# A change to a kernel

A Trainium2 kernel in raw Bass. Each change is traced through the code before it is run; then its result is given, and at the end why.

## The inputs

From the reference program:

~~~python
D_MODEL = 2048
BATCH = 1
SEQ = 256
DEPTH = 1
DEC_BATCH = 8
DEC_SEQ = 4
PAST_LEN = 2048
PAGE_SIZE = 128
HG_HEADS = 16
HG_DK = 128
HG_DV = 128
HG_CHUNK = 32
GDN_QK_HEADS = 16
GDN_V_HEADS = 32
GDN_DK = 128
GDN_DV = 128
GDN_CHUNK = 64
CONV_W = 4
D_FF = 4 * D_MODEL
NORM_EPS = 1e-6
HG_W = HG_HEADS * HG_DK
HG_VW = HG_HEADS * HG_DV
GDN_QK_W = GDN_QK_HEADS * GDN_DK
GDN_V_W = GDN_V_HEADS * GDN_DV
CONV_CH = 2 * GDN_QK_W + GDN_V_W
GDN_SCALE = GDN_DK ** -0.5
IN_SPLITS = (HG_W, HG_W, HG_VW, HG_VW, GDN_QK_W, GDN_QK_W, GDN_V_W, GDN_V_W, GDN_V_HEADS, GDN_V_HEADS, D_MODEL, D_MODEL)
N_IN = 4 * HG_W + 2 * GDN_QK_W + 2 * GDN_V_W + 2 * GDN_V_HEADS + 2 * D_MODEL
kernel_name = "hybrid_hgrn2_gdn_decoder_step"
_drawn_inputs = setup_inputs
def setup_inputs(seed: int = 0) -> dict:
    key = jax.random.key(seed)
    ks = jax.random.split(key, 24)
    f32 = jnp.float32
    def nrm(k, shape, scale):
        return jax.random.normal(k, shape, f32) * scale
    dt = jnp.exp(jax.random.uniform(ks[14], (DEPTH, GDN_V_HEADS), f32, math.log(1e-3), math.log(1e-1)))
    return {
        "x_prompt": nrm(ks[0], (BATCH, SEQ, D_MODEL), 1.0),
        "x_sample": nrm(ks[1], (DEC_BATCH, DEC_SEQ, D_MODEL), 1.0),
        "state_hgrn": nrm(ks[2], (DEPTH, DEC_BATCH, HG_HEADS, HG_DK, HG_DV), 0.5),
        "state_gdn": nrm(ks[3], (DEPTH, DEC_BATCH, GDN_V_HEADS, GDN_DK, GDN_DV), 0.1),
        "cache_conv": nrm(ks[4], (DEPTH, DEC_BATCH, CONV_W - 1, CONV_CH), 1.0),
        "c_prompt": nrm(ks[5], (BATCH, D_MODEL), 1.0),
        "c_sample": nrm(ks[6], (DEC_BATCH, D_MODEL), 1.0),
        "lb_logits": nrm(ks[7], (DEPTH + 1, HG_W), 0.1),
        "w_ada": nrm(ks[8], (DEPTH, D_MODEL, 6 * D_MODEL), 0.5 * D_MODEL ** -0.5),
        "b_ada": nrm(ks[9], (DEPTH, 6 * D_MODEL), 0.02),
        "norm_g": 1.0 + nrm(ks[10], (DEPTH, 4, D_MODEL), 0.02),
        "w_in": nrm(ks[11], (DEPTH, D_MODEL, N_IN), D_MODEL ** -0.5),
        "conv_w": nrm(ks[12], (DEPTH, CONV_W, CONV_CH), CONV_W ** -0.5),
        "A_log": jnp.log(jax.random.uniform(ks[13], (DEPTH, GDN_V_HEADS), f32, 1.0, 16.0)),
        "dt_bias": dt + jnp.log(-jnp.expm1(-dt)),
        "hg_norm_g": 1.0 + nrm(ks[15], (DEPTH, HG_DV), 0.02),
        "gdn_norm_g": 1.0 + nrm(ks[16], (DEPTH, GDN_DV), 0.02),
        "w_out_hg": nrm(ks[17], (DEPTH, HG_VW, D_MODEL), HG_VW ** -0.5),
        "w_out_gdn": nrm(ks[18], (DEPTH, GDN_V_W, D_MODEL), GDN_V_W ** -0.5),
        "w_o": nrm(ks[19], (DEPTH, D_MODEL, D_MODEL), D_MODEL ** -0.5),
        "w_up": nrm(ks[20], (DEPTH, D_MODEL, D_FF), D_MODEL ** -0.5),
        "w_down": nrm(ks[21], (DEPTH, D_FF, D_MODEL), D_FF ** -0.5),
    }
def setup_inputs(seed=0):
    import zlib
    import numpy as np
    out = dict(_drawn_inputs(seed))
    spreads = {}
    factors = {}
    for name, (base, spread) in spreads.items():
        noise = np.random.default_rng([zlib.crc32(name.encode()), seed]).standard_normal(out[name].shape)
        drawn = base * np.exp(spread * noise) if base else spread * noise
        out[name] = jnp.asarray(drawn.astype(out[name].dtype))
    for name, factor in factors.items():
        out[name] = (out[name] * factor).astype(out[name].dtype)
    return out
~~~

## The kernel

This version passes the check below. Parts that the changes do not touch are left out, as marked.

~~~python
from contextlib import ExitStack
import concourse.bass as bass
from concourse import mybir
F32 = mybir.dt.float32
F32R = mybir.dt.float32r
ALU = mybir.AluOpType
ACT = mybir.ActivationFunctionType
TABLE_SET = "natural_log_exp_and_others"
P = 128
RAW = 8
SPLIT = 4
PK = 4
AHEAD = 3
EPS = 1e-6
SIGNALS = (
# ... lines 16 to 26 left out
    "g_qw g_sw g_qws g_vtt g_vns g_vx g_dss g_s0 g_sdec g_snew g_o g_osq g_oss g_ossln "
    "g_ors g_ohi g_olo g_zexp g_z g_stored g_stored_s "
    "t_den t_out t_stored0 t_stored1 t_in0 t_in1 t_s2 t_s3 m_hi m_lo w_sum w_ss w_ln w_rs w_h w_hsq "
    "w_xin w_clear w_t2 w_xturned b_lo b_hi y_turned y_out"
).split()
COUNTS_ON = {
    "lb_exp": "x_rs", "beta_exp": "x_rs", "soft_ln": "x_rs", "soft_den": "lb_diff", "bg_made": "lb_diff",
    "g_d": "h_turned", "g_kk": "h_ds", "g_y": "h_ss", "g_uts": "h_o", "g_qn": "h_qexp", "g_nln": "h_ln",
    "g_nrs": "h_gexp", "g_nsq": "h_tok", "g_nss": "h_qden", "g_sf": "h_qrec", "g_qpt": "h_sq", "g_ex": "h_ssln", "g_wcp": "h_rs", "g_ocp": "h_e",
    "g_cden": "h_gden", "g_crec": "h_grec", "g_zden": "h_fden",
# ... lines 37 to 45 stand in the diff
MIXED_BEFORE = (0, 2, 4, 6, 10, 12, 14, 16, 16)
MIXED_PIECES = 4 * MIXED_SLABS + 16
PRO_PIECES = (2, 3, 5, 6, 8, 9, 11, 12)
# ... lines 49 to 81 left out
def hybrid_layer(nc, x_prompt, x_sample, state_hgrn, state_gdn, cache_conv, c_prompt, c_sample, lb_logits,
# ... lines 83 to 85 left out
    TP, D = x_prompt.shape[1:]
    NB, TS = x_sample.shape[:2]
    NS = NB * TS
    T = TP + NS
    KT = D // P
    HH = state_hgrn.shape[2]
    GH = state_gdn.shape[2]
    GJ = GH // 2
    HC, GC = 32, 64
# ... lines 95 to 139 left out
        before = sum(16 * MIXED_BLOCKS for stage in MIXED if stage + KT <= slab)
        return At(slab, n, slabs, before, mixed)
    ADA_LOADS = 16 * ADA_BLOCKS
    with ExitStack() as ctx:
        def scoped(stack):
            def sb(name, shape, dt=F32):
                return stack.enter_context(nc.sbuf_tensor(name, shape, dt))
            return sb
        sb = scoped(ctx)
        sg = {n: ctx.enter_context(nc.semaphore(n)) for n in SIGNALS}
# ... lines 150 to 173 left out
        ident = sb("ident", [P, P])
        ones = sb("ones", [P, P])
        smask = sb("smask", [NS, NS])
        cm4 = sb("cm4", [P, NB])
# ... lines 178 to 180 left out
        m_str_s = sb("m_str_s", [NS, NS])
# ... lines 182 to 185 left out
        tab = sb("tab", [P, GH, 34])
        with ExitStack() as front:
            sb = scoped(front)
            hmask = sb("hmask", [P, P])
# ... lines 190 to 195 stand in the diff
            bgT = sb("bgT", [P, 3, 2 * GH])
            gx = sb("gx", [P, 2, 2, GH])
            gxs = sb("gxs", [NS, NB, GH])
            bgs = sb("bgs", [P, 576])
            bge = sb("bge", [P, 3, GH])
# ... lines 201 to 236 left out
        with ExitStack() as part:
# ... lines 238 to 241 left out
            gC = sb("g_C", [P, 4, T])
            gz = sb("g_z", [P, 2, T])
            gcc = sb("g_cc", [P, 4, P])
            gtail = sb("g_tail", [P, 4, 27])
            gtk = sb("g_tk", [P, 3, P])
# ... lines 247 to 253 stand in the diff
            gqpT = sb("g_qpT", [P, 2, TP])
            gGR = sb("g_GR", [P, 2, 2, 2, P])
# ... lines 256 to 267 left out
            gPU = sb("g_PU", [P, 4, P])
            gPUs = sb("g_PUs", [NS, 2, NS])
# ... lines 270 to 280 stand in the diff
            gn1 = sb("g_n1", [P, 2, T])
            gn2 = sb("g_n2", [P, 2, T])
            gsc = sb("g_sc", [P, 2, 25])
# ... lines 284 to 302 left out
        R = {b: ctx.enter_context(nc.psum_tensor(f"bank{b}", [P, 512], F32)) for b in range(2, 8)}
# ... lines 304 to 462 left out
        def _(pe):
            mm, turn = nc.tensor.matmul, nc.tensor.transpose
# ... lines 465 to 553 left out
            def bg_steps(s):
                if s == 10:
                    pe.wait_ge(sg["bg_made"], 3)
                    for a in range(3):
                        rows_ = P if a < 2 else NS
                        last = turn(R[4][0:rows_, 64 * a:64 * a + 64], bg[:, 0, a * P:a * P + rows_], ident[0:64, 0:64])
                    last.then_inc(sg["bg_turned"], 1)
                if s == 14:
                    pe.wait_ge(sg["bg_taken"], 1)
                    pe.wait_ge(sg["consts_made"], 2)
# ... lines 564 to 570 stand in the diff
            def hgrn_steps(s, n):
                if s == 0:
                    pe.wait_ge(sg["h_decayed"], n + 1)
                    pe.wait_ge(sg["h_decayed_p"], n + 1)
                    pe.wait_ge(sg["h_new"], 8 * n)
                    pe.wait_ge(sg["h_rs"], n)
                    for a in range(2):
                        turn(R[2][:, a * P:(a + 1) * P], hX[:, 3, a * P:(a + 1) * P], ident[:, :])
                        turn(R[2][:, (2 + a) * P:(3 + a) * P], hi_[:, a * P:(a + 1) * P], ident[:, :])
                    turn(R[3][:, 0:P], hk4[:, :, :].rearrange("p g t -> p (g t)"), ident[:, :])
# ... lines 581 to 584 left out
                if s == 8:
                    pe.wait_ge(sg["h_tok"], n + 1)
                    pe.wait_ge(sg["h_spread"], n + 1)
                    pe.wait_ge(sg["h_step"], 8 * n)
# ... lines 589 to 606 left out
                if s in (15, 16):
                    first, end = ((1, 5), (5, NHC))[s - 15]
                    pe.wait_ge(sg["h_step"], 8 * n + end - 1)
# ... lines 610 to 635 left out
            pe.wait_ge(sg["h_ohi"], HH)
# ... lines 637 to 639 left out
            def delta_first(s, j):
# ... lines 641 to 646 left out
                if s in (16, 24):
                    k = (s - 16) // 8
                    pe.wait_ge(sg["g_nsq"], EARLIER + 2 * j + k + 1)
                    pe.wait_ge(sg["g_qn"], EARLIER + 2 * j + k)
                    pe.wait_ge(sg["g_halo"], j + 1)
                    pe.wait_ge(sg["g_vt"], EARLIER + j)
                    mm(R[7][:, 0:T], ones[:, :], gns[:, 0, :], start=True, stop=True).then_inc(sg["g_nss"], 1)
                if s == 30:
                    pe.wait_ge(sg["g_qn"], EARLIER + 2 * j + 2)
# ... lines 656 to 658 left out
                    mm(R[4][0:NS, 0:2 * NS], gC[:, 1, TP:T], gC[:, 0:2, TP:T], start=True, stop=True).then_inc(sg["g_kk"], 1)
                if s == 31:
# ... lines 661 to 668 left out
                    mm(R[4][0:NS, 448:512], m_str_s[:, :], gGRs[:, 1].rearrange("p e s -> p (e s)"), start=True,
                       stop=True).then_inc(sg["g_d"], 1)
                if s == 42:
                    pe.wait_ge(sg["g_c"], 4 * (j + 1))
                    pe.wait_ge(sg["g_qn"], EARLIER + 2 * j + 2)
# ... lines 674 to 676 left out
                    pe.wait_ge(sg["g_st"], 4 * j)
                    for k in range(4):
# ... lines 679 to 685 stand in the diff
                    for k in range(4):
                        last = turn(R[7][0:27, k * P:(k + 1) * P], gtail[:, k, :], ident[:, :])
                    last.then_inc(sg["g_tail_turned"], 1)
            def delta_second(s, n, halos):
                if s == 1:
                    pe.wait_ge(sg["g_qp"], n + 1)
                    pe.wait_ge(sg["g_tokv"], EARLIER + n + 1)
# ... lines 693 to 711 left out
                if s in UT:
                    l = UT.index(s) + 1
# ... lines 714 to 719 stand in the diff
                        last = mm(R[2][:, p * P:(p + 1) * P], gT[:, p, :], gPU[:, p, :], start=True, stop=True)
                    if l == 1:
# ... lines 722 to 724 left out
                if s == 8:
                    pe.wait_ge(sg["g_unew"], 5 * n + 1)
                    pe.wait_ge(sg["g_tokd"], EARLIER + n + 1)
# ... lines 728 to 733 left out
                if s in (9, 10, 11, 12):
                    if s == 9:
                        pe.wait_ge(sg["g_qw"], n + 1)
                        pe.wait_ge(sg["g_s0"], 32 * (n + 1))
                    for i in range(*((0, 5), (5, 8), (8, 11), (11, 2 * NB))[s - 9]):
                        e, b = i // NB, i % NB
                        last = mm(R[4][:, 64 * e + 8 * b:64 * e + 8 * b + 8], gS0[:, e, b, :],
                                  gQW[:, e, b].rearrange("p k t -> p (k t)"), start=True, stop=True)
                    if s == 12:
                        last.then_inc(sg["g_sw"], 1)
# ... lines 744 to 750 stand in the diff
                    pe.wait_ge(sg["g_vx"], 2 * n + e + 1)
                    pe.wait_ge(sg["g_qws"], n + 1)
# ... lines 753 to 759 stand in the diff
                    pe.wait_ge(sg["g_unew"], 5 * n + 5)
                    pe.wait_ge(sg["g_tnew"], 4 * n + 4)
# ... lines 762 to 767 left out
                    last.then_inc(sg["g_w"], 1)
                if s in DS:
# ... lines 770 to 773 left out
                    a, col = c // 2, 2 * P * (c % 2)
# ... lines 775 to 778 left out
                if s in WS:
# ... lines 780 to 783 left out
                    rows_ = slice(0, GC if c == 2 else P)
# ... lines 785 to 789 left out
                if s == 37:
# ... lines 791 to 793 left out
                    pe.wait_ge(sg["g_vt"], EARLIER + n + 1)
# ... lines 795 to 887 left out
        def _(act):
# ... lines 889 to 914 left out
            for c in range(ADA_BLOCKS):
                for l in range(8):
# ... lines 917 to 926 left out
                    if (c, l) == (1, 4):
                        act.wait_ge(sg["pro_act"], 3)
                        f(xss[:, 1, :], xss[:, 0, :], ACT.Ln, scale=1.0 / D, bias=eps[:, :]).then_inc(sg["pro_act"], 1)
                        act.wait_ge(sg["pro_act"], 4)
                        f(xss[:, 2, :], xss[:, 1, :], ACT.Exp, scale=-0.5).then_inc(sg["x_rs"], 1)
                        act.wait_ge(sg["lb_diff"], 1)
                        f(lbx[:, 2:4, :], lbx[:, 0:2, :], ACT.Exp).then_inc(sg["lb_exp"], 1)
                    if c > 2 and c % 2 == 1 and l in (0, 2, 4, 6):
                        a_out(4 * (c // 2 - 1) + l // 2)
            def split_hi(at, k):
# ... lines 937 to 940 left out
                f(whi[:, s], raw[:, r], ACT.Copy).then_inc(sg["hi_made"], 1)
            def slab_done(at, k):
                act.wait_ge(sg["piece_used"], at.slab_end(k))
            def mod_out(at, k, q):
                if at.mixed and (k, q) == (MIXED_SLABS - 1, 2):
                    act.wait_ge(sg["piece_used"], at.pieces_before(at.piece(k, q)))
                    f(mod_rows[at.slab0][:, 0:AW], R[4][0:2 * NC, :], ACT.Copy).then_inc(sg["ada_rows"], 1)
# ... lines 948 to 964 left out
            def bg_steps(s):
                if s == 1:
                    slab_done(pos(S_BG), 0)
                    f(bg[0:GH, 1, :], acc[0][0:GH, 0:T], ACT.Exp, scale=-1.0).then_inc(sg["beta_exp"], 1)
                if s == 3:
                    act.wait_ge(sg["acc_free0"], 1)
                    f(bg[GH:2 * GH, 2, :], bg[GH:2 * GH, 1, :], ACT.Abs).then_inc(sg["soft_exp"], 1)
                    act.wait_ge(sg["soft_exp"], 1)
                    f(bg[GH:2 * GH, 3, :], bg[GH:2 * GH, 2, :], ACT.Exp, scale=-1.0)
                    f(bgc[GH:2 * GH, 2:3], bgc[GH:2 * GH, 1:2], ACT.Exp).then_inc(sg["soft_exp"], 1)
                if s == 5:
                    act.wait_ge(sg["soft_den"], 2)
                    f(bg[GH:2 * GH, 2, :], bg[GH:2 * GH, 4, :], ACT.Ln).then_inc(sg["soft_ln"], 1)
# ... lines 978 to 984 stand in the diff
                    f(bgs[:, 192:576], R[3][:, 0:384], ACT.Exp).then_inc(sg["chunk_exp"], 1)
            def sigmoid(buf, out, exp_done, log_done, result):
# ... lines 987 to 989 left out
                f(out, buf, ACT.Exp, scale=-1.0).then_inc(result, 1)
            def hgrn_own(at, s, i):
                if s == 8:
                    slab_done(at, 0)
                    act.wait_ge(sg[f"acc_free{at.bank(1)}"], at.drained(1))
                    f(he[:, :], acc[at.bank(0)][:, 0:T], ACT.Exp, scale=-1.0).then_inc(sg["h_qexp"], 1)
                    sigmoid(he[:, :], he[:, :], (sg["h_qexp"], i + 1), (sg["h_qden"], i + 1), sg["h_qrec"])
                if s == 16:
                    slab_done(at, 1)
                    act.wait_ge(sg[f"acc_free{at.bank(0)}"], at.drained(0) + 1)
                    f(he[:, :], acc[at.bank(1)][:, 0:T], ACT.Exp,
                      scale=-1.0).then_inc(sg[f"acc_free{at.bank(1)}"], 1)
# ... lines 1002 to 1006 left out
                if s == 22:
                    act.wait_ge(sg["h_diff"], i + 1)
                    act.wait_ge(sg["h_new"], 8 * i)
# ... lines 1010 to 1014 left out
                    f(hE[:, 3, :], hD[:, 1, :], ACT.Exp).then_inc(sg["h_e"], 1)
                if s == 24:
# ... lines 1017 to 1019 left out
                    f(hi_[:, :], acc[at.bank(2)][:, 0:T], ACT.Copy).then_inc(sg[f"acc_free{at.bank(2)}"], 1)
                if s == 32:
                    slab_done(at, 3)
                    act.wait_ge(sg["h_f"], i + 1)
                    f(he[:, :], acc[at.bank(3)][:, 0:T], ACT.Exp, scale=-1.0).then_inc(sg["h_gexp"], 1)
                    sigmoid(he[:, :], he[:, :], (sg["h_gexp"], i + 1), (sg["h_gden"], i + 1), sg["h_grec"])
            def hgrn_prev(s, n):
                if s == 1:
# ... lines 1028 to 1031 left out
                    f(hst[:, :, :], R[3][:, 0:2 * P].rearrange("p (k d) -> p k d", d=P), ACT.Copy).then_inc(sg["h_tok"], 1)
# ... lines 1033 to 1036 left out
                if s == 20:
                    act.wait_ge(sg["h_ss"], n + 1)
                    act.wait_ge(sg["h_t1"], n)
                    f(hse[:, :], R[4][:, 0:T], ACT.Ln, scale=1.0 / P, bias=eps[:, :]).then_inc(sg["h_ssln"], 1)
                    act.wait_ge(sg["h_ssln"], n + 1)
                    f(hrs[:, :], hse[:, :], ACT.Exp, scale=-0.5).then_inc(sg["h_rs"], 1)
                if s == 23:
                    act.wait_ge(sg["h_out"], n + 1)
                    f(ohi[:, n, :] if isinstance(n, int) else ohi[:, bass.ds(n, 1), :].squeeze(1), hof[:, :], ACT.Copy).then_inc(sg["h_ohi"], 1)
# ... lines 1046 to 1056 left out
            def gate(at, k, g, pairs):
                slab_done(at, k)
                act.wait_ge(sg["t_out"], atleast0(g - 1))
                f(pa[:, k % 2, :], acc[at.bank(k)][:, 0:T], ACT.Exp,
                  scale=-1.0).then_inc(sg[f"acc_free{at.bank(k)}"], 1)
# ... lines 1062 to 1081 left out
            def delta_own(at, s, j):
                if s == 5:
                    act.wait_ge(sg["g_tap"], 4 * j)
                    for k, (first, mul, size) in enumerate(((0, 1, 1), (GJ, 1, 1), (2 * GJ, 2, 2))):
                        src = taps[:, :, first + j * mul:first + j * mul + size] if isinstance(j, int) else \
                            taps[:, :, bass.ds(first + j * mul, size)]
# ... lines 1088 to 1093 stand in the diff
                    f(gGRs[:, :].rearrange("p k e s -> p (k e s)"), R[4][0:NS, 384:512], ACT.Exp).then_inc(sg["g_ex"], 1)
                if s in (8, 16, 24, 32):
# ... lines 1096 to 1099 left out
                    f(gU[:, k, 3:3 + TP], src[:, 0:TP], ACT.Copy)
                    f(sample_of(gU[:, k, :], TS)[:, :, 3:], src[:, TP:T].rearrange("p (b t) -> p b t", t=TS),
                      ACT.Copy).then_inc(sg[f"acc_free{at.bank(k)}"], 1)
                if s in (12, 20, 28, 36):
# ... lines 1104 to 1107 left out
                    f(gce[:, 0:CW], gca[:, 0:CW], ACT.Exp, scale=-1.0).then_inc(sg["g_cexp"], 1)
                    m = 4 * j + k + 1
                    sigmoid(gce[:, 0:CW], gce[:, 0:CW], (sg["g_cexp"], m), (sg["g_cden"], EARLIER + m), sg["g_crec"])
                if s in (14, 22):
# ... lines 1112 to 1114 left out
                    f(gns[:, 0, :], gC[:, k, :], ACT.Square).then_inc(sg["g_nsq"], 1)
                if s in (17, 25):
# ... lines 1117 to 1120 left out
                    f(R[7][:, 0:T], gns[:, 1, :], ACT.Exp, scale=-0.5).then_inc(sg["g_nrs"], 1)
                if s == 43:
                    act.wait_ge(sg["g_tail_turned"], j + 1)
                    act.wait_ge(sg["g_tail_stored"], 96 * j)
                    f(gto[:, :, :], R[7][0:27, :].rearrange("p (k d) -> p k d", d=P), ACT.Copy).then_inc(sg["g_tail_out"], 1)
                if s == 45:
# ... lines 1127 to 1130 left out
                    for a in range(3):
                        m = P if a < 2 else NS
# ... lines 1133 to 1138 stand in the diff
                    act.wait_ge(sg["g_c"], 4 * j + 4)
                    act.wait_ge(sg["g_z"], 2 * j + k)
                    f(gce[:, 0:T], acc[at.bank(4 + k)][:, 0:T], ACT.Exp, scale=-1.0).then_inc(sg["g_zexp"], 1)
                if s == 46:
                    sigmoid_z(2 * j + 1)
            def sigmoid_z(m):
                sigmoid(gce[:, 0:T], gce[:, 0:T], (sg["g_zexp"], m), (sg["g_zden"], EARLIER + m), sg["g_zrec"])
            VN = (22, *WS)
            def delta_prev(s, n, slot):
                if s == 1:
                    act.wait_ge(sg["g_qk_turned"], n + 1)
                    for e in range(2):
                        bank = (R[6], R[5])[e]
                        f(gqpT[:, e, :], bank[:, 0:TP], ACT.Copy)
                        last = f(gQW[:, e, :, 0, :], bank[:, TP:T].rearrange("p (b t) -> p b t", t=TS), ACT.Copy)
# ... lines 1154 to 1156 left out
                if s in PU:
# ... lines 1158 to 1160 left out
                    if l == 1:
                        last = f(gPUs[:, :, :], R[5][0:NS, 0:2 * NS].rearrange("p (e s) -> p e s", s=NS), ACT.Copy)
                    last.then_inc(sg["g_pucp"], 1)
                if s == 8:
                    act.wait_ge(sg["g_uts"], EARLIER + n + 1)
                    f(gQW[:, :, :, 1, :], R[7][:, 0:2 * NS].rearrange("p (e b t) -> p e b t", e=2, t=TS), ACT.Copy,
                      scale=-1.0).then_inc(sg["g_qw"], 1)
                if s == 12:
                    act.wait_ge(sg["g_sw"], n + 1)
                    act.wait_ge(sg["g_oadd"], EARLIER + n)
# ... lines 1171 to 1176 stand in the diff
                    f(gPU[:, :, :], R[3][:, :].rearrange("p (q s) -> p q s", s=P), ACT.Copy, scale=-1.0).then_inc(sg["g_wcp"], 1)
                if s in VN:
# ... lines 1179 to 1181 left out
                    f(gvn[r0:r0 + GC, a], (R[2], R[6])[a][r0:r0 + GC, 0:2 * P].rearrange("p (e v) -> p e v", v=P),
                      ACT.Copy).then_inc(sg["g_vn"], 1)
# ... lines 1184 to 1191 left out
                if s == 40:
                    act.wait_ge(sg["g_oss"], n + 1)
                    act.wait_ge(sg["g_olo"], n)
                    for e in range(2):
                        f(gn2[:, e, :], (R[7], R[4])[e][:, 0:T], ACT.Ln, scale=1.0 / P, bias=eps[:, :]).then_inc(sg["g_ossln"], 1)
                    act.wait_ge(sg["g_ossln"], 2 * n + 2)
                    f(gn1[:, :, :], gn2[:, :, :], ACT.Exp, scale=-0.5).then_inc(sg["g_ors"], 1)
                if s == 43:
                    act.wait_ge(sg["g_out"], EARLIER + n + 1)
                    f(ohi[:, bass.ds(2 * slot, 2), :] if not isinstance(slot, int) else ohi[:, 2 * slot:2 * slot + 2, :],
                      gn2[:, :, :], ACT.Copy).then_inc(sg["g_ohi"], 1)
# ... lines 1203 to 1212 left out
            def first_half(at, n):
                for k in range(MIXED_SLABS):
# ... lines 1215 to 1217 left out
                    f(pb[:, k % 2, :], acc[at.bank(k)][:, 0:T], ACT.Copy).then_inc(sg[f"acc_free{at.bank(k)}"], 1)
# ... lines 1219 to 1235 left out
            def mixed(at, n):
                for k in range(MIXED_SLABS):
# ... lines 1238 to 1242 left out
                    f(block_of(mix, 2 * n, k)[:, 0:TP], acc[at.bank(k)][:, 0:TP], ACT.Copy,
                      scale=mod_of(2, MIXED_SLABS * n + k)[:, 0:1])
# ... lines 1245 to 1293 left out
            with act.Fori(0, KT // 2) as n:
                at = ff_pos(FG - 1, n + KT // 2)
                for k in range(2):
# ... lines 1297 to 1300 left out
                    f(block_of(wsq, n, k)[:, 0:TP], block_of(mix, n, k)[:, 0:TP], ACT.Copy,
                      scale=mod_of(5, 2 * n + k)[:, 0:1]).then_inc(sg["w_hs"], 1)
# ... lines 1303 to 1310 left out
        def _(dve):
            ts, tt_, stt, rec = nc.vector.tensor_scalar, nc.vector.tensor_tensor, nc.vector.scalar_tensor_tensor, nc.vector.reciprocal
            copy, flip = nc.vector.tensor_copy, nc.vector.transpose
            MUL, ADD, SUB = ALU.mult, ALU.add, ALU.subtract
# ... lines 1315 to 1366 left out
            for c in range(ADA_BLOCKS):
                for l in range(8):
# ... lines 1369 to 1373 left out
                    if (c, l) in ((0, 1), (0, 3)):
                        rows_ = slice(NS, 2 * NS) if l == 1 else slice(2 * NS, P)
# ... lines 1376 to 1446 left out
            def bg_steps(s):
                if s == 2:
# ... lines 1449 to 1451 left out
                    ts(bg[hi2, 1, :], acc[0][hi2, 0:T], bgc[hi2, 0:1], None, ADD).then_inc(sg["acc_free0"], 1)
                    step(ts(bg[lo_, 2, :], bg[lo_, 1, :], 1.0, None, ADD))
                    step(rec(bg[lo_, 0, :], bg[lo_, 2, :]))
                if s == 4:
                    dve.wait_ge(sg["soft_exp"], 2)
                    ts(bg[hi2, 4, :], bg[hi2, 3, :], 1.0, None, ADD).then_inc(sg["soft_den"], 1)
                if s == 6:
# ... lines 1459 to 1461 left out
                    step(tt_(bg[hi2, 4, :], bg[hi2, 3, :], bg[hi2, 2, :], ADD))
                    ts(bg[hi2, 0, :], bg[hi2, 4, :], bgc[hi2, 2:3], -1.0, MUL, MUL).then_inc(sg["bg_made"], 1)
                if s == 11:
                    dve.wait_ge(sg["bg_turned"], 1)
                    step(copy(bgT[:, 0:2, :], R[4][:, 0:128].rearrange("p (a h) -> p a h", h=2 * GH)))
                    step(copy(bgT[0:NS, 2, :], R[4][0:NS, 128:192]))
                    for a in range(2):
                        for c in range(2):
# ... lines 1470 to 1475 stand in the diff
                    dve.wait_ge(sg["chunk_exp"], 1)
                    m = P if a < 2 else NS
                    sums = bgs[:, 0:128].rearrange("p (k a h) -> p k a h", k=2, a=2)[:, :, a] if a < 2 else \
                        bgs[0:NS, 128:192].rearrange("p (k h) -> p k h", k=2)
                    copy(tab[0:m, :, a], bgT[0:m, a, 0:GH])
# ... lines 1481 to 1487 stand in the diff
                if s == 31:
                    copy(tab[:, :, 18:30], bgs[:, 192:576].rearrange("p (c h) -> p h c", h=GH)).then_inc(sg["tab_made"], 1)
            def at_chunk(ap, which):
                p_, s_ = ap[:, 0:TP].rearrange("p (c t) -> p c t", t=HC), ap[:, TP:T].rearrange("p (b t) -> p b t", t=TS)
                kp, ks = (HC // 2, TS // 2) if which == "middle" else (HC - 1, TS - 1)
                return (p_[:, :, kp:kp + 1].to_broadcast([P, NHC, HC]), s_[:, :, ks:ks + 1].to_broadcast([P, NB, TS]))
            def by_chunk(ap):
                return ap[:, 0:TP].rearrange("p (c t) -> p c t", t=HC), ap[:, TP:T].rearrange("p (b t) -> p b t", t=TS)
# ... lines 1496 to 1498 left out
            def hgrn_own(at, s, i):
                if s == 9:
                    dve.wait_ge(sg["h_decayed_p"], i)
                    silu(at, 0, i, "q", hq[:, :])
                    copy(hsc[:, :], lbt[:, i, :] if isinstance(i, int) else lbt[:, bass.ds(i, 1), :].squeeze(1)).then_inc(sg["h_sc"], 1)
                if s == 17:
# ... lines 1505 to 1507 left out
                    ts(hf[:, :], he[:, :], hsc[:, 1:2], hsc[:, 0:1], MUL, ADD).then_inc(sg["h_f"], 1)
                    dve.wait_ge(sg["h_f"], i + 1)
                    ts(hk[:, :], hf[:, :], -1.0, 1.0, MUL, ADD).then_inc(sg["h_k"], 1)
                if s == 20:
                    dve.wait_ge(sg["h_ln"], i + 1)
                    nc.vector.tensor_tensor_scan(hG[:, :], reset[:, :], hlf[:, :], 0.0, MUL, ADD).then_inc(sg["h_scan"], 1)
# ... lines 1514 to 1528 left out
            def hgrn_prev(at, s, n):
# ... lines 1530 to 1540 left out
                if s in (10, 11):
# ... lines 1542 to 1545 left out
                    for c in range(4 * (s - 10), 4 * (s - 9)):
                        add = R[5 + c // 4][:, (c % 4) * P:(c % 4 + 1) * P]
                        if c == 0:
                            copy(hS[:, 0, :], add).then_inc(sg["h_step"], 1)
                        else:
                            dve.wait_ge(sg["h_step"], 8 * n + c)
                            end = c * HC + HC - 1
                            stt(hS[:, c, :], hS[:, c - 1, :], hE[:, 2, end:end + 1], add, MUL, ADD).then_inc(sg["h_step"], 1)
                if s in (13, 14):
                    dve.wait_ge(sg["h_s0"], 16 * (n + 1))
                    for b in range(4 * (s - 13), 4 * (s - 12)):
                        end = TP + b * TS + TS - 1
                        stt(hSn[:, b, :], hS0[:, b, :], hE[:, 2, end:end + 1], R[2 + b // 4][:, (b % 4) * P:(b % 4 + 1) * P],
                            MUL, ADD).then_inc(sg["h_new"], 1)
                if s == 21:
                    dve.wait_ge(sg["h_rs"], n + 1)
                    stt(ht1[:, :], R[7][:, 0:T], vec[:, 0, 6 * KT:6 * KT + 1], hrs[:, :], MUL, MUL).then_inc(sg["h_t1"], 1)
                    dve.wait_ge(sg["h_t1"], n + 1)
                    dve.wait_ge(sg["h_ohi"], n)
                    dve.wait_ge(sg[f"acc_free{at.bank(1)}"], at.drained(1))
                    tt_(hof[:, :], ht1[:, :], hsg[:, :], MUL).then_inc(sg["h_out"], 1)
                if s == 24:
                    dve.wait_ge(sg["h_ohi"], n + 1)
                    o_, h_ = (olo[:, n, :], ohi[:, n, :]) if isinstance(n, int) else \
                        (olo[:, bass.ds(n, 1), :].squeeze(1), ohi[:, bass.ds(n, 1), :].squeeze(1))
                    tt_(o_, hof[:, :], h_.bitcast(F32), SUB).then_inc(sg["h_olo"], 1)
# ... lines 1572 to 1590 left out
            def delta_clears(k):
                if k == 0:
# ... lines 1593 to 1606 stand in the diff
                if k == 3:
                    nc.vector.memset(gcc[:, :, :], 0.0)
                    nc.vector.memset(gkl[:, :, :, :, :], 0.0).then_inc(sg["g_zero"], 1)
# ... lines 1610 to 1625 left out
            def delta_own(at, s, j):
# ... lines 1627 to 1630 left out
                if s in (10, 18, 26, 34):
# ... lines 1632 to 1639 left out
                    for a in range(1, 4):
                        dve.wait_ge(sg["g_part"], 3 * (4 * j + k) + a)
                        stt(gca[:, 0:CW], gU[:, k, a:a + CW], gcw[:, k, a:a + 1], gca[:, 0:CW], MUL,
                            ADD).then_inc(sg["g_part" if a < 3 else "g_tap"], 1)
                if s in (13, 21, 29, 37):
# ... lines 1645 to 1649 left out
                    tt_(gC[:, k, TP:T].rearrange("p (b t) -> p b t", t=TS), sample_of(gca[:, :], TS)[:, :, 0:TS],
                        sample_of(gce[:, :], TS)[:, :, 0:TS], MUL).then_inc(sg["g_c"], 1)
# ... lines 1652 to 1656 left out
                if s in (19, 27):
                    k = (s - 19) // 8
                    dve.wait_ge(sg["g_nrs"], EARLIER + 2 * j + k + 1)
                    stt(gC[:, k, :], gC[:, k, :], (QSCALE, 1.0)[k], R[7][:, 0:T], MUL, MUL).then_inc(sg["g_qn"], 1)
                if s == 22:
                    dve.wait_ge(sg["g_gr"], EARLIER + j)
                    copy(gsf[:, :, :], head(tab, 2 * j, 2)[:, :, 0:9]).then_inc(sg["g_sf"], 1)
                if s == 33:
# ... lines 1665 to 1669 left out
                    dve.wait_ge(sg["g_w"], j)
# ... lines 1671 to 1693 left out
                if s == 41:
                    dve.wait_ge(sg["g_sdec"], 2 * j)
                    dve.wait_ge(sg["g_st"], 4 * j)
                    dve.wait_ge(sg["g_tokd"], EARLIER + j)
                    dve.wait_ge(sg["g_qp"], j)
                    copy(gsc[:, :, :], head(tab, 2 * j, 2)[:, :, 9:34]).then_inc(sg["g_sc"], 1)
                if s == 44:
# ... lines 1701 to 1708 stand in the diff
                            bank, col = token_place(2 + e, a)
                            last = ts(gbv[0:m, a, e, :], bank[0:m, col:col + P], gsf[0:m, e, a:a + 1], None, MUL)
                    last.then_inc(sg["g_tokv"], 1)
                if s in (42, 48):
# ... lines 1713 to 1717 left out
                    copy(gca[:, 0:T], acc[at.bank(4 + k)][:, 0:T]).then_inc(sg[f"acc_free{at.bank(4 + k)}"], 1)
                    drained(at, 4 + k)
# ... lines 1720 to 1725 stand in the diff
            UNEW = (6, 10, 12, 16, 19)
            def delta_prev(s, n, slot):
                if s == 7:
# ... lines 1729 to 1736 stand in the diff
                    dve.wait_ge(sg["g_u1"], EARLIER + n + 1)
                    dve.wait_ge(sg["g_unew"], 5 * n + l - 1)
                    if l == 1:
                        tt_(gUs[0:NS, :, :], gUs[0:NS, :, :], R[4][0:NS, 0:2 * NS].rearrange("p (e s) -> p e s", s=NS), SUB)
                    tt_(gUi[:, :, :], gUi[:, :, :], R[2][:, :].rearrange("p (q s) -> p q s", s=P), SUB).then_inc(sg["g_unew"], 1)
# ... lines 1742 to 1747 stand in the diff
                    dve.wait_ge(sg["g_sdec"], 2 * n + e + 1)
                    for a in range(2):
                        h_ = gS0[:, e, 4 * a:4 * a + 4, :]
                        last = tt_(h_, h_, R[4 + a][:, :].rearrange("p (b v) -> p b v", v=P), ADD)
# ... lines 1752 to 1771 left out
                if s == 42:
# ... lines 1773 to 1776 left out
                    stt(go[:, :, :], go[:, :, :], vec[:, 0, 6 * KT + 1:6 * KT + 2], gn1[:, :, :], MUL, MUL).then_inc(sg["g_ot1"], 1)
                    dve.wait_ge(sg["g_ot1"], EARLIER + n + 1)
                    tt_(gn2[:, :, :], go[:, :, :], gz[:, :, :], MUL).then_inc(sg["g_out"], 1)
                if s == 43:
                    dve.wait_ge(sg["g_ohi"], n + 1)
                    tt_(head(olo, 2 * slot, 2), gn2[:, :, :], head(ohi, 2 * slot, 2).bitcast(F32), SUB).then_inc(sg["g_olo"], 1)
# ... lines 1783 to 1951 left out
        def _(pool):
            pt, ps = nc.gpsimd.tensor_tensor, nc.gpsimd.tensor_scalar
            MUL, SUB = ALU.mult, ALU.subtract
# ... lines 1955 to 2102 left out
            def own(j):
# ... lines 2104 to 2107 left out
                pool.wait_ge(sg["g_tokqk"], EARLIER + j + 1)
                pool.wait_ge(sg["g_ds"], 4 * j)
                def scaled(out, m, a, col):
                    return pt(out, gtk[0:m, a, :].unsqueeze(1).to_broadcast([m, 2, P]),
                              gsc[0:m, :, col:col + 1].to_broadcast([m, 2, P]), MUL)
                for a in range(3):
                    m = P if a < 2 else NS
# ... lines 2115 to 2122 stand in the diff
                    pt(gat[:, a], gGR[:, a, 1], gQKm[:, a, :].unsqueeze(1).to_broadcast([P, 2, P]), MUL)
                pt(gats[0:NS, :, :], gGRs[:, 1], gQKms[:, :].unsqueeze(1).to_broadcast([NS, 2, NS]), MUL).then_inc(sg["g_attn"], 1)
            def level(n, l):
# ... lines 2126 to 2130 left out
                last = pt(glev[:, l % 2], gA[:, :, :], levm[:, l, :].unsqueeze(1).to_broadcast([P, 4, P]), MUL)
# ... lines 2132 to 2134 left out
            def prev(n, between=None, cache=False):
# ... lines 2136 to 2142 left out
                    store_prompt(n - 1)
                level(n, 5)
# ... lines 2145 to 2156 stand in the diff
                for e in range(2):
                    pool.dma_start(pair_of(gdn_sample, n)[e], gS0[:, e]).then_inc(sg["g_stored_s"], 16)
# ... lines 2159 to 2252 left out
~~~

## The check

Each version is built for the chip and then run in the instruction-level simulator with its race detector on. The run must end, and the outputs must be finite and agree with the reference within bounds. A version can fail by a data race, a semaphore race, a deadlock, NaN or inf, wrong values, a read of memory that it has not written, or a refusal by the build. The simulator fills memory that was never written with NaN and refuses most reads of bytes that still belong to an earlier tile. The race detector takes semaphore waits and drains, with what follows from them, as order. Queue order serves between TensorE's matmuls and transposes, except in the row-tile case below; on another engine it does not order a compute instruction's write after an earlier compute instruction's read, whatever the distance. It also counts as data races, when nothing orders them, two engines on one PSUM bank and 32-partition quadrant, reads included; two matmuls from different row tiles of one tiling mode into one bank and quadrant; and two Pool instructions in which different Q7 cores both read or both write the same 16 partitions, the cores being counted from each operand's start partition. A wait on an engine's compute instruction covers its earlier compute instructions. Most reads of SBUF or PSUM bytes last written under another tensor's name are refused, padding included.

## Change 1, to the kernel above

~~~diff
--- before.py
+++ after.py
@@ -37,9 +37,10 @@
     "g_zrec": "h_frec", "g_sc": "h_sc", "g_tokv": "h_f", "g_tokqk": "h_k", "g_a": "h_scan", "g_qkm": "h_diff",
     "g_u1": "h_decayed", "g_oadd": "h_at", "g_ot1": "h_t1", "g_out": "h_out", "g_gr": "h_spread",
     "g_tokd": "h_decayed_p", "g_vt": "h_olo", "f_hi": "m_hi", "f_lo": "m_lo", "w_t1": "t_s3", "b_tmp": "t_s2",
-    "f_sq": "b_lo", "y_stored": "c_in", "w_xcp": "g_sw", "w_hs": "g_qw", "b_a": "g_w",
+    "f_sq": "b_lo", "y_stored": "c_in", "w_xcp": "g_sw", "w_hs": "g_qw", "b_a": "g_w", "g_khi": "h_ohi", "g_klo": "h_step", "g_vlo": "h_new",
 }
 EARLIER = 16
+EARLIER8 = 8 * EARLIER
 def atleast0(count):
     return max(count, 0) if isinstance(count, int) else count
 MIXED_SLABS = 4
@@ -190,6 +191,7 @@
             reset = sb("reset", [P, T])
             cm32 = sb("cm32", [P, P // HC])
             cm4w = sb("cm4w", [P, 4 * NB])
+            mstr4 = sb("mstr4", [NS, 4, NS])
             lbt = sb("lbt", [P, HH, 2])
             bg = sb("bg", [2 * GH, 5, T])
             bgc = sb("bgc", [2 * GH, 3])
@@ -247,7 +249,9 @@
             gbv = sb("g_bv", [P, 3, 2, P])
             gbek = sb("g_bek", [P, 3, 2, P])
             gkl = sb("g_kl", [P, 2, 2, 2, P])
-            gkls = sb("g_kls", [P, 2, P])
+            gkst = sb("g_kst", [P, 2, P], F32R)
+            gvst = sb("g_vst", [P, 2, P], F32R)
+            gck4 = gvst[:, 0, :].bitcast(F32)
             gqp = sb("g_qp", [P, 3, 2, P])
             gvn = gqp
             gns = sb("g_ns", [P, 2, T])
@@ -270,11 +274,11 @@
             glevs = gPUs
             gQW = sb("g_QW", [P, 2, NB, 2, TS])
             gqws = sb("g_qws", [P, 2, NB, 2, TS])
-            guTs = sb("g_uTs", [P, 2, NS])
+            guTs = sb("g_uTs", [P, 2, 4, NS])
             gvns = sb("g_vns", [P, 2, P])
             with ExitStack() as rows_out:
                 gto = scoped(rows_out)("g_to", [27, 4, P])
-            gvX = sb("g_vX", [P, NB, P])
+            gvX = sb("g_vX", [P, NB, P], F32R)
             gS = sb("g_S", [P, 4, 2, P])
             gS0 = sb("g_S0", [P, 2, NB, P])
             go = sb("g_o", [P, 2, T])
@@ -564,7 +568,7 @@
                     mm(R[5][:, 0:64], m_incl[:, :], bgT[:, 0:2, GH:2 * GH], start=True, stop=True)
                     mm(R[5][:, 64:128], m_str[:, :], bgT[:, 0:2, GH:2 * GH], start=True, stop=True)
                     mm(R[5][0:NS, 128:160], smask[:, :], bgT[0:NS, 2, GH:2 * GH], start=True, stop=True)
-                    mm(R[5][0:NS, 160:192], m_str_s[:, :], bgT[0:NS, 2, GH:2 * GH], start=True, stop=True)
+                    mm(R[5][:, 160:192], mstr4[:, :, :].rearrange("p g t -> p (g t)"), bgT[0:NS, 2, GH:2 * GH], start=True, stop=True)
                     mm(R[3][:, 0:128], ones[:, :], gx[:, :, :, :].rearrange("p a c h -> p (a c h)"), start=True, stop=True)
                     mm(R[3][:, 128:384], ones[0:NS, :], gxs[:, :, :].rearrange("p b h -> p (b h)"), start=True,
                        stop=True).then_inc(sg["chunk_sums"], 1)
@@ -679,7 +683,10 @@
                         for a in range(3):
                             m = P if a < 2 else NS
                             bank, col = token_place(k, a)
-                            last = turn(bank[0:m, col:col + P], gC[:, k, a * P:a * P + m], ident[:, :])
+                            if (k, a) == (1, 2):
+                                turn(bank[:, col:col + P], gck4, ident[:, :])
+                            else:
+                                last = turn(bank[0:m, col:col + P], gC[:, k, a * P:a * P + m], ident[:, :])
                     last.then_inc(sg["g_turned"], 1)
                     pe.wait_ge(sg["g_tail"], j + 1)
                     pe.wait_ge(sg["g_ors"], j)
@@ -714,6 +721,7 @@
                     pe.wait_ge(sg["g_pucp"], 5 * n + l)
                     if l == 1:
                         pe.wait_ge(sg["g_t1"], n + 1)
+                        pe.wait_ge(sg["g_klo"], EARLIER8 + n + 1)
                     else:
                         pe.wait_ge(sg["g_tnew"], 4 * n + l - 1)
                     for p in range(4):
@@ -744,7 +752,7 @@
                 if s == 14:
                     pe.wait_ge(sg["g_vt"], EARLIER + n + 1)
                     for e in range(2):
-                        last = turn(R[5][0:NS, e * P:(e + 1) * P], guTs[:, e, :], ident[:, :])
+                        last = turn(R[5][:, e * P:(e + 1) * P], guTs[:, e].rearrange("p g t -> p (g t)"), ident[:, :])
                     last.then_inc(sg["g_vtt"], 1)
                 if s in (18, 22):
                     e = (s - 18) // 4
@@ -753,7 +761,7 @@
                     pe.wait_ge(sg["g_vns"], n + 1)
                     pe.wait_ge(sg["g_snew"], 2 * n + e)
                     for a in range(2):
-                        last = mm(R[4 + a][:, :], gkls[:, e, :], gvX[:, 4 * a:4 * a + 4, :].rearrange("p b v -> p (b v)"),
+                        last = mm(R[4 + a][:, :], gkst[:, e, :], gvX[:, 4 * a:4 * a + 4, :].rearrange("p b v -> p (b v)"),
                                   start=True, stop=True)
                     last.then_inc(sg["g_dss"], 1)
                 if s == 21:
@@ -978,7 +986,8 @@
                 if s == 18:
                     act.wait_ge(sg["chunk_sums"], 1)
                     f(bgs[:, 0:128], R[5][:, 0:128], ACT.Exp)
-                    f(bgs[0:NS, 128:192], R[5][0:NS, 128:192], ACT.Exp)
+                    f(bgs[0:NS, 128:160], R[5][0:NS, 128:160], ACT.Exp)
+                    f(bgs[:, 160:192], R[5][:, 160:192], ACT.Exp)
                     act.wait_ge(sg["bg_taken"], 1)
                     f(bge[:, 0:2, :], bgT[:, 0:2, GH:2 * GH], ACT.Exp)
                     f(bge[0:NS, 2, :], bgT[0:NS, 2, GH:2 * GH], ACT.Exp)
@@ -1088,6 +1097,9 @@
                         last = f(gcw[:, k:k + size, :].rearrange("p b a -> p a b"), src, ACT.Copy)
                     last.then_inc(sg["g_cw"], 1)
                 if s == 32:
+                    act.wait_ge(sg["g_qn"], EARLIER + 2 * j + 2)
+                    act.wait_ge(sg["g_dss"], 2 * j)
+                    f(gck4.rearrange("p (g t) -> p g t", t=NS), gC[:, 1, TP:T].unsqueeze(1).to_broadcast([P, 4, NS]), ACT.Copy)
                     act.wait_ge(sg["g_d"], EARLIER + j + 1)
                     for a in range(2):
                         f(gGR[:, a].rearrange("p k e s -> p (k e s)"), R[2 + a][:, :], ACT.Exp)
@@ -1133,6 +1145,10 @@
                         for e in range(2):
                             last = f(gqp[0:m, a, e, :], R[3][0:m, a * P:(a + 1) * P], ACT.Copy, scale=gsc[0:m, e, a:a + 1])
                     last.then_inc(sg["g_qp"], 1)
+                    act.wait_ge(sg["g_dss"], 2 * j)
+                    for e in range(2):
+                        last = f(gkst[:, e, :], R[2][:, 2 * P:3 * P], ACT.Copy, scale=gsc[:, e, 5:6])
+                    last.then_inc(sg["g_khi"], 1)
                 if s in (42, 48):
                     k = (s - 42) // 6
                     slab_done(at, 4 + k)
@@ -1171,6 +1187,7 @@
                     f(gqws[:, :].rearrange("p e b k t -> p (e b k t)"), R[4][:, 0:128], ACT.Copy).then_inc(sg["g_qws"], 1)
                 if s == 15:
                     act.wait_ge(sg["g_vtt"], n + 1)
+                    f(gvst[:, :, :], R[5][:, 0:2 * P].rearrange("p (e v) -> p e v", v=P), ACT.Copy)
                     f(gvns[0:NS, :, :], R[5][0:NS, 0:2 * P].rearrange("p (e v) -> p e v", v=P), ACT.Copy).then_inc(sg["g_vns"], 1)
                 if s == 22:
                     act.wait_ge(sg["g_w"], n + 1)
@@ -1470,6 +1487,7 @@
                             ts(gx[:, a, c, :], bgT[:, a, GH:2 * GH], cm64[:, c:c + 1], None, MUL)
                     for b in range(NB):
                         last = ts(gxs[:, b, :], bgT[0:NS, 2, GH:2 * GH], cm4[0:NS, b:b + 1], None, MUL)
+                    last = copy(mstr4[:, :, :], m_str_s[:, :].unsqueeze(1).to_broadcast([NS, 4, NS]))
                     last.then_inc(sg["bg_taken"], 1)
                 if s in (25, 27, 29):
                     a = (s - 25) // 2
@@ -1481,7 +1499,7 @@
                     copy(tab[0:m, :, 3 + a], bgT[0:m, a, GH:2 * GH])
                     stt(tab[0:m, :, 6 + a], bgT[0:m, a, 0:GH], -1.0, bge[0:m, a, :], MUL, MUL)
                     for k in range(2):
-                        copy(tab[0:m, :, 9 + 3 * k + a], sums[:, k])
+                        copy(tab[0:m, :, 9 + 3 * k + a], sums[:, k]) if (a, k) != (2, 1) else copy(tab[:, :, 14], bgs[:, 160:192])
                     for c in range(2 if a < 2 else 0):
                         ts(tab[:, :, 30 + 2 * a + c], sums[:, 1], cm64[:, c:c + 1], None, MUL)
                     step(tt_(tab[0:m, :, 15 + a], bgT[0:m, a, 0:GH], sums[:, 0], MUL))
@@ -1593,14 +1611,10 @@
                     dve.wait_ge(sg["h_olo"], HH)
                     dve.wait_ge(sg["h_stored"], 32 * HH)
                     nc.vector.memset(gU[:, :, 0:3], 0.0)
-                    for rows_ in (slice(NS, 2 * NS), slice(2 * NS, P)):
-                        nc.vector.memset(gvX[rows_, :, :], 0.0)
                 for rows_ in (slice(NS, 2 * NS), slice(2 * NS, P)) if k == 1 else ():
-                    nc.vector.memset(gkls[rows_, :, :], 0.0)
                     nc.vector.memset(gvns[rows_, :, :], 0.0)
                     nc.vector.memset(gats[rows_, :, :], 0.0)
                     nc.vector.memset(gUs[rows_, :, :], 0.0)
-                    nc.vector.memset(gtk[rows_, 2, :], 0.0)
                 for rows_ in (slice(NS, 2 * NS), slice(2 * NS, P)) if k == 2 else ():
                     for t in (gqp, gbek, gbv):
                         nc.vector.memset(t[rows_, 2, :, :], 0.0)
@@ -1701,8 +1715,7 @@
                     dve.wait_ge(sg["g_turned"], j + 1)
                     dve.wait_ge(sg["g_tokd"], EARLIER + j)
                     dve.wait_ge(sg["g_w"], j)
-                    copy(gtk[:, 0:2, :], R[2][:, 0:2 * P].rearrange("p (a d) -> p a d", d=P))
-                    copy(gtk[0:NS, 2, :], R[2][0:NS, 2 * P:3 * P]).then_inc(sg["g_tokqk"], 1)
+                    copy(gtk[:, :, :], R[2][:, 0:3 * P].rearrange("p (a d) -> p a d", d=P)).then_inc(sg["g_tokqk"], 1)
                     for e in range(2):
                         for a in range(3):
                             m = P if a < 2 else NS
@@ -1720,6 +1733,11 @@
                 if s == 46:
                     dve.wait_ge(sg["g_out"], EARLIER + j)
                     silu_z(2 * j + 1, 0)
+                    low = slice(2 * NS, P)
+                    dve.wait_ge(sg["g_khi"], EARLIER + j + 1)
+                    for e in range(2):
+                        last = stt(gkst[low, e, :], R[2][low, 2 * P:3 * P], gsc[low, e, 5:6], gkst[low, e, :].bitcast(F32), MUL, SUB)
+                    last.then_inc(sg["g_klo"], 1)
             def silu_z(m, k):
                 dve.wait_ge(sg["g_zrec"], EARLIER + m)
                 tt_(gz[:, k, :], gca[:, 0:T], gce[:, 0:T], MUL).then_inc(sg["g_z"], 1)
@@ -1729,8 +1747,11 @@
                     silu_z(2 * n + 2, 1)
                 if s == 12:
                     dve.wait_ge(sg["g_qws"], n + 1)
-                    tt_(guTs[:, :, :].rearrange("p e (b t) -> p e b t", t=TS), R[7][:, 64:128].rearrange("p (e b t) -> p e b t", e=2, t=TS),
-                        gqws[:, :, :, 1, :], ADD).then_inc(sg["g_vt"], 1)
+                    for e in range(2):
+                        last = tt_(guTs[:, e].rearrange("p g (b t) -> p g b t", t=TS),
+                                   R[7][:, 64 + e * NS:64 + (e + 1) * NS].rearrange("p (b t) -> p b t", t=TS).unsqueeze(1)
+                                   .to_broadcast([P, 4, NB, TS]), gqws[:, e, :, 1, :].unsqueeze(1).to_broadcast([P, 4, NB, TS]), ADD)
+                    last.then_inc(sg["g_vt"], 1)
                 if s in UNEW:
                     l = UNEW.index(s) + 1
                     dve.wait_ge(sg["g_ut"], 5 * n + l)
@@ -1742,6 +1763,11 @@
                     if l < 5:
                         dve.wait_ge(sg["g_unew"], 5 * n + l)
                         flip(gT[:, :, :].rearrange("p q s -> p (q s)"), gUi[:, :, :].rearrange("p q s -> p (q s)")).then_inc(sg["g_tnew"], 1)
+                if s == 17:
+                    dve.wait_ge(sg["g_vns"], n + 1)
+                    for rows_ in (slice(NS, 2 * NS), slice(3 * NS, P)):
+                        last = tt_(gvst[rows_, :, :], R[5][rows_, 0:2 * P].rearrange("p (e v) -> p e v", v=P), gvst[rows_, :, :].bitcast(F32), SUB)
+                    last.then_inc(sg["g_vlo"], 1)
                 if s in (19, 23):
                     e = (s - 19) // 4
                     dve.wait_ge(sg["g_dss"], 2 * n + e + 1)
@@ -2115,8 +2141,8 @@
                     scaled(gbek[0:m, a], m, a, 6 + a)
                 for a in range(2):
                     for c in range(2):
-                        scaled(gkl[:, a, c], P, a, 21 + 2 * a + c)
-                scaled(gkls[0:NS], NS, 2, 5).then_inc(sg["g_tokd"], 1)
+                        last = scaled(gkl[:, a, c], P, a, 21 + 2 * a + c)
+                last.then_inc(sg["g_tokd"], 1)
                 pool.wait_ge(sg["g_qkm"], EARLIER + j + 1)
                 pool.wait_ge(sg["g_o"], j)
                 for a in range(2):
@@ -2145,12 +2171,12 @@
                 pool.wait_ge(sg["g_sw"], n + 1)
                 for e in range(2):
                     pt(gS0[:, e], gS0[:, e], gsc[:, e, 13:21].unsqueeze(2).to_broadcast([P, NB, P]), MUL).then_inc(sg["g_sdec"], 1)
-                pool.wait_ge(sg["g_vns"], n + 1)
+                pool.wait_ge(sg["g_vlo"], EARLIER8 + n + 1)
                 pool.wait_ge(sg["g_tail_stored"], 96 * (n + 1))
                 for e in range(2):
                     pool.wait_ge(sg["g_dss"], 2 * n + e)
-                    pt(gvX[0:NS, :, :], gvns[0:NS, e, :].unsqueeze(1).to_broadcast([NS, NB, P]),
-                       cm4[0:NS, :].unsqueeze(2).to_broadcast([NS, NB, P]), MUL).then_inc(sg["g_vx"], 1)
+                    pt(gvX[:, :, :], gvst[:, e, :].bitcast(F32).unsqueeze(1).to_broadcast([P, NB, P]),
+                       cm4[:, :].unsqueeze(2).to_broadcast([P, NB, P]), MUL).then_inc(sg["g_vx"], 1)
                 if between:
                     between()
                 pool.wait_ge(sg["g_snew"], 2 * n + 2)
~~~

### Trace

1. The hunks, in order.
- `COUNTS_ON`: `g_khi` counts on `h_ohi`, `g_klo` on `h_step`, `g_vlo` on `h_new`; `EARLIER8` = 128.
- New `mstr4` [32,4,32] in `front`.
- `gkls` is replaced by `gkst` and `gvst` [128,2,128] F32R; `gck4` is `gvst[:, 0, :]` viewed as F32.
- `guTs` becomes [128,2,4,32]; `gvX` becomes F32R.
- PE `bg_steps` 14: `R[5][:, 160:192]` on 128 partitions from `mstr4`.
- PE `delta_first` 42: the (1,2) transpose reads `gck4` and writes 128 rows.
- PE UT level 1: new wait on `g_klo`.
- PE `delta_second` 14: 128-row transposes into `R[5][:, 0:256]`.
- PE 18/22: the matmul takes `gkst`.
- ACT 18: `bgs[:, 160:192]` on 128 partitions.
- ACT own 32: writes `gck4`.
- ACT own 45: reads `R[2][:, 256:384]` into `gkst`, increments `g_khi`.
- ACT prev 15: `gvst` from R[5].
- DVE 11 fills `mstr4`; `tab[:, :, 14]` gets 128 rows.
- DVE clears of `gvX`, `gkls`, `gtk` removed.
- DVE 44: one copy `R[2][:, 0:384]` into `gtk`.
- DVE 46: low part of `gkst` on rows 64:128, `g_klo`.
- DVE prev 12 writes `guTs` four times over; prev 17 writes low parts of `gvst`, `g_vlo`.
- Pool: `g_tokd` moves to the last `gkl` write; `gvX` is written on 128 rows after `g_vlo`.

2. Do the counter offsets match? `h_ohi` gains 1 per head, and `pe.wait_ge(sg["h_ohi"], HH)` gives 16 = `EARLIER`. `h_step` gains 8 per head (c = 0..7), and `h_new` gains 8 per head (b = 0..7), so both end at 128 = `EARLIER8`. For j = 0 the waits are 17, 129, 129; for j = 7 they are 24, 136, 136; for j = 15 they are 32, 144, 144. Each counter keeps its engine: ACT for `h_ohi`, DVE for the other two. Each gains one increment per pair, so the counts agree.

3. Is the arithmetic consistent? The four 32-row groups of `gkst` hold hi, hi, lo, lo. Those of `gvst` hold hi, lo, hi, lo (rows 32:64 and 96:128 are subtracted). The contraction over 128 rows gives (hi+lo)·(hi+lo). The scale `gsc[:, e, 5]` is `tab` column 9+5 = 14, now written on all 128 rows from `bgs[:, 160:192]`. That comes from a matmul whose stationary `mstr4` is 32×128. `cm4` is now read on rows 32:128; its fill is left out.

4. Is `mstr4` written before PE reads it? The copy carries `bg_taken`, and PE waits `pe.wait_ge(sg["bg_taken"], 1)`. The writer of `m_str_s` is left out.

5. The write of `gck4` at ACT 32 against earlier users of `gvst`. Pool read `gvst` for pair j−1 before each `g_vx`; PE waits on `g_vx` before `g_dss`, and ACT waits `g_dss >= 2*j`. That covers both Pool reads and, through `g_vlo`, the DVE writes. The input `gC[:, 1]` is covered by `g_qn >= 16+2j+2`.

6. Does the PE transpose of `gck4` wait for that copy? The copy has no increment of its own. A later ACT instruction at step 32 increments `g_ex`. The printed PE waits at 42 ahead of that transpose are `g_c`, `g_qn` and `g_st`. `g_c` for k = 3 comes from DVE step 37, which multiplies by `gce`, the result of the ACT sigmoid at step 36, issued after step 32. A wait on an engine's compute instruction covers its earlier compute instructions, so `g_c >= 4(j+1)` carries the order, given the DVE wait on `g_crec` in lines left out. The transpose is not `last`, but the k = 3 transposes come after it on PE and carry `g_turned`.

7. Who reads bank R[2] after the transposes? PE puts k = 1 at `R[2][:, 0:384]`, as DVE's `copy(gtk[:, :, :], R[2][:, 0:3 * P]...)` shows. Two engines now read it:
- DVE step 44, after `g_turned >= j+1`: the `gtk` copy, all four quadrants. The `gbv` loop also reads `token_place(2+e, a)` banks, then increments `g_tokv`.
- ACT step 45, new: `f(gkst[:, e, :], R[2][:, 2 * P:3 * P], ...)`, all four quadrants.

The Trainium skill, page "PSUM — Partial Sum Buffer", states that ScalarE and VectorE on one bank and quadrant collide even when both only read, and even on disjoint columns. The check counts that as a race.

8. Does anything order the two reads? The new ACT wait is only `g_dss >= 2*j`. For j = 0 that is 0 and orders nothing. For j = 1 it is 2, made by PE in `delta_second` step 22 of pair 0, well before DVE step 44 of pair 1. The older waits at step 45 (lines 1127 to 1130) are left out. They served `gqp` from R[3] with `gsc`, so they need PE's `g_turned` and DVE's `g_sc` from step 41, which precedes step 44. In the other direction, DVE 44 waits on `g_turned`, `g_tokd` and `g_w`, none of which follows ACT 45 of the same pair.

The q transposes take R[3][0:384] and the k transposes R[2][0:384]. The v transposes need 6 more 128-column places. If `token_place` puts one in the spare columns 384:512 of R[3], the passing code needed ACT 45 to wait on `g_tokv`, and that wait would also order the new read. Those lines are left out. On the printed lines no ACT wait names `g_tokv` or `g_tokqk`, so the pair is likely unordered.

9. DVE 46 against ACT 45. `g_khi >= 17+j` puts DVE's read of R[2] and its update of `gkst` after both ACT copies. The `stt` has SBUF operands starting at partition 64 together. PE's next write to R[2] at UT level 1 waits on `g_klo`, which also covers the `gkst` read at step 18. The overwrite of `gkst` for the next pair waits on `g_dss >= 2j`.

10. ACT prev 15 writes `gvst` from R[5]. The PE read of `gck4` precedes the `g_vtt` transposes in PE order, and ACT waits on `g_vtt`. DVE 17 reads R[5] after `g_vns`, so it follows both ACT reads. PE writes R[5] at step 18 after `g_vx`, which follows `g_vlo`, which follows DVE 17. The two `tt_` touch different rows.

11. The wider write `R[5][:, 0:256]` at PE 14 now covers quadrants 1 to 3. ACT read `R[5][:, 0:TP]` at prev step 1. PE's step 9 wait on `g_qw` (ACT step 8) covers it. DVE 12 reads R[7] after `g_qws`, as before.

12. Removed clears and operands. `gvX`, `gkst` and `gtk[:, 2]` are now written on all 128 rows before their reads, and the waits in `delta_clears` stay. The Pool `pt` has all operands starting at partition 0. It writes an F32R output; the Trainium skill does not say whether a Pool compute instruction may write float32r. SBUF grows by about 1 KiB for `gvst`, 768 B for `guTs` and 512 B for `mstr4`; the total cannot be formed.

13. Weighing. Counts, values and first writes close on printed lines. The open item is steps 7 and 8: ACT and DVE read bank R[2] on the same quadrants, first at j = 0, with no printed wait between them. A wait in lines 1127 to 1130 could close it, and a build refusal over space or the F32R Pool output remains possible. The forecast is a PSUM bank conflict reported as a data race.

Verdict before the run: it fails with a data race (chance of passing: 42 in 100).

### Result

The version failed with a data race.

~~~text
PsumBankConflict: PSUM bank conflict (core 0): Activation READ(bank2) and the earlier DVE READ(bank2) both use PSUM bank 2, partitions 0-31, and nothing orders them: the earlier instruction is DVE instruction #1383 and engine Activation is only synchronized with DVE instructions through #1379.
Prior Instruction I-14825 : DVE TensorScalarPtr out=[dt.float32@g_bv_set:[[768, 128], [1, 128]]] in=[dt.float32@bank2_set+384:[[512, 128], [1, 128]], dt.float32@g_sf_set:[[18, 128], [1, 1]]] op0=AluOpType.mult reverse0=False op1=AluOpType.bypass reverse1=False apply_transpose=False is_tensor_scalar_addr=False is_scalar_tensor_tensor=False is_tensor_tensor_scan=False negate_second_output=False 
Current Instruction I-10309 : ACT Activation wait:S[g_dss]>=0 out=[dt.float32r@g_kst_set:[[256, 128], [1, 128]]] in=[dt.float32@bank2_set+256:[[512, 128], [1, 128]], 0, dt.float32@g_sc_set+5:[[50, 128], [1, 1]], 0] func=ActivationFunctionType.Copy 
~~~

## Trying a fix

Steps 7 and 8 found it: DVE #1383, the `gbv` read at `bank2_set+384`, meets the ACT read at `bank2_set+256` into `gkst`; ACT is ordered only through DVE #1379. `g_dss>=0` orders nothing, so ACT must wait for `g_tokv`, which step 44's last read increments.

~~~diff
--- before.py
+++ after.py
@@ -1146,4 +1146,5 @@
                             last = f(gqp[0:m, a, e, :], R[3][0:m, a * P:(a + 1) * P], ACT.Copy, scale=gsc[0:m, e, a:a + 1])
                     last.then_inc(sg["g_qp"], 1)
+                    act.wait_ge(sg["g_tokv"], EARLIER + j + 1)
                     act.wait_ge(sg["g_dss"], 2 * j)
                     for e in range(2):
~~~

`g_tokv` counts on `h_f`, which reaches 16 in the heads, so `EARLIER + j + 1` names this pair's step 44. Its last instruction covers every bank 2 read there. DVE reaches 44 without needing ACT 45 of the same pair, so no cycle appears on printed lines. DVE 46 still follows `g_khi`. The remaining risk is a fault the early stop hid, such as rows of `cm4` above 32 or the float32r values; passing is more likely than not. Chance of passing: 77 in 100.

The patched version passed the check.

The run confirms that the added wait removes the conflict and that no other fault of the check remains; the patched version was not run on a chip. It is a cure: `g_tokv`, at 17 for j = 0, puts the ACT copies after DVE's bank 2 reads of step 44. All of the change stays. Given up is the overlap of those copies, and of the ACT work after them, with the `gtk` and `gbv` reads.

## Why change 1 failed

The rule comes from the Trainium skill, page "PSUM — Partial Sum Buffer": two engines that access one bank and quadrant at the same time collide, read against read and on disjoint columns included. Before the change the printed ACT reads at `s == 45` were of `R[3]` alone, so the `gbv` loop met no ScalarE access there on bank 2. By that page, overlapping reads on a chip would give status 1004 and mostly wrong data (not run).

The trace in hindsight. Steps 7 and 8 decided it. Step 7 led with the `gtk` copy; the message names the `gbv` `ts`, the first of its loop. The `gtk` copy stands directly before it on DVE, so it too was unordered. Step 8 rested on left-out lines, `token_place` and ACT's older waits. Its conditional supposed a v transpose in `R[3]` columns 384:512; the message shows one at column 384 of bank 2, and no older wait covered it. Steps 3, 4 and 6 also leaned on left-out lines, so step 13 went too far in saying that counts, values and first writes close on printed lines. Step 9 took UT level 1 for PE's next write to `R[2]`, although lines 693 to 711, which come before it, are left out. The build accepted both the space and the F32R Pool output, which the patched version keeps.

To carry over. When a change adds a ScalarE or VectorE access to a PSUM bank, list every access that another engine makes to that bank and quadrant, TensorE writes, reads and other columns included, and find the wait or chain of waits that orders each against the new one. Evaluate each new wait at the first trip, where a count such as `2 * j` is 0.
